# A change to a kernel

A Trainium2 kernel in raw Bass. Each change is traced through the code before it is run; then its result is given, and at the end why.

## The inputs

From the reference program:

~~~python
D_MODEL = 2048
BATCH = 1
SEQ = 256
DEPTH = 1
N_HEADS = 16
HEAD_DIM = 128
D_ATTN = N_HEADS * HEAD_DIM
MOBA_BLOCK = 256
MOBA_TOPK = 3
Q_CHUNK = 16
ROPE_THETA = 500000.0
ROT_DIM = HEAD_DIM // 4
D_RNN = 2048
N_RNN_BLOCKS = 16
RNN_BLOCK = D_RNN // N_RNN_BLOCKS
CONV_WIDTH = 4
LRU_C = 8.0
MEM_LEN = 256
MEM_HEADS = 4
MEM_HEAD_DIM = 128
D_MEM = MEM_HEADS * MEM_HEAD_DIM
D_FF = -(-8 * D_MODEL // (3 * 256)) * 256
IN_WIDTH = 2 * D_RNN + 3 * D_ATTN + 2 * D_MODEL
RMS_EPS = 1e-6
NEG_INF = -1e30
kernel_name = "hawk_moba_gated_hybrid"
_drawn_inputs = setup_inputs
def setup_inputs(seed: int = 0) -> dict:
    key = jax.random.key(seed)
    ks = jax.random.split(key, 32)
    f32 = jnp.float32
    def nrm(k, shape, fan_in):
        return jax.random.normal(k, shape, f32) * (fan_in ** -0.5)
    def gain(k, shape):
        return 1.0 + 0.02 * jax.random.normal(k, shape, f32)
    def bias(k, shape):
        return 0.01 * jax.random.normal(k, shape, f32)
    L = DEPTH
    x = jax.random.normal(ks[0], (BATCH, SEQ, D_MODEL), f32)
    mem = jax.random.normal(ks[1], (BATCH, MEM_LEN, D_MODEL), f32)
    offset = jax.random.randint(ks[2], (BATCH, 1), 0, 1024, dtype=jnp.int32)
    positions = (offset + jnp.arange(SEQ, dtype=jnp.int32)[None, :]).astype(jnp.int32)
    a_init = jax.random.uniform(ks[3], (L, D_RNN), f32, 0.9, 0.999)
    lru_lambda = jnp.log(a_init) - jnp.log1p(-a_init)
    return {
        "x": x,
        "mem": mem,
        "positions": positions,
        "norm_mix_g": gain(ks[4], (L, D_MODEL)),
        "w_in": nrm(ks[5], (L, D_MODEL, IN_WIDTH), D_MODEL),
        "conv_w": nrm(ks[6], (L, CONV_WIDTH, D_RNN), CONV_WIDTH),
        "conv_b": bias(ks[7], (L, D_RNN)),
        "lru_w_a": nrm(ks[8], (L, N_RNN_BLOCKS, RNN_BLOCK, RNN_BLOCK), RNN_BLOCK),
        "lru_b_a": bias(ks[9], (L, D_RNN)),
        "lru_w_i": nrm(ks[10], (L, N_RNN_BLOCKS, RNN_BLOCK, RNN_BLOCK), RNN_BLOCK),
        "lru_b_i": bias(ks[11], (L, D_RNN)),
        "lru_lambda": lru_lambda,
        "w_rnn_proj": nrm(ks[12], (L, D_RNN, D_MODEL), D_RNN),
        "w_attn_proj": nrm(ks[13], (L, D_ATTN, D_MODEL), D_ATTN),
        "w_mix_out": nrm(ks[14], (L, D_MODEL, D_MODEL), D_MODEL),
        "norm_xq_g": gain(ks[15], (L, D_MODEL)),
        "norm_mem_g": gain(ks[16], (L, D_MODEL)),
        "w_xq": nrm(ks[17], (L, D_MODEL, D_MEM), D_MODEL),
        "w_xkv": nrm(ks[18], (L, D_MODEL, 2 * D_MEM), D_MODEL),
        "w_xo": nrm(ks[19], (L, D_MEM, D_MODEL), D_MEM),
        "norm_ffn_g": gain(ks[20], (L, D_MODEL)),
        "w_ffn_gate": nrm(ks[21], (L, D_MODEL, D_FF), D_MODEL),
        "w_ffn_up": nrm(ks[22], (L, D_MODEL, D_FF), D_MODEL),
        "w_ffn_down": nrm(ks[23], (L, D_FF, D_MODEL), D_FF),
        "norm_final_g": gain(ks[24], (D_MODEL,)),
    }
def setup_inputs(seed=0):
    import zlib
    import numpy as np
    out = dict(_drawn_inputs(seed))
    spreads = {}
    factors = {'norm_mix_g': 7.397,
     'conv_b': 7.219,
     'lru_b_a': 8.0,
     'lru_b_i': 8.0,
     'norm_xq_g': 8.0,
     'norm_mem_g': 8.0,
     'norm_ffn_g': 16.387,
     'norm_final_g': 8.076}
    for name, (base, spread) in spreads.items():
        noise = np.random.default_rng([zlib.crc32(name.encode()), seed]).standard_normal(out[name].shape)
        drawn = base * np.exp(spread * noise) if base else spread * noise
        out[name] = __import__('jax').numpy.asarray(drawn.astype(out[name].dtype))
    for name, factor in factors.items():
        out[name] = (out[name] * factor).astype(out[name].dtype)
    return out
~~~

## The kernel

This version passes the check below. Parts that the changes do not touch are left out, as marked.

~~~python
import numpy as np
import concourse.bass as bass
from concourse import mybir
from contextlib import ExitStack
F32 = mybir.dt.float32
F32R = mybir.dt.float32r
I32 = mybir.dt.int32
ALU = mybir.AluOpType
ACT = mybir.ActivationFunctionType
AX = mybir.AxisListType.X
P = 128
SEQ, D, F, MEM = 256, 2048, 5632, 256
TT = SEQ // P
GW = 512
KG = D // GW
NB = GW // P
KT = D // P
R = 4
LEAD = R
CK = 2
CG = KT // CK
WARM_UP = 4
EPS = 1e-6
ATT_SCALE = float(P) ** -0.5
FA, FB = 6, 5
ROT = 16
IN_COLS = {"xr": 0, "yr": D, "q": 2 * D, "k": 3 * D, "v": 4 * D, "g_rnn": 5 * D, "g_attn": 6 * D}
GELU_C = 0.7978845608028654
TWO_PI = 6.283185307179586
MAGIC = 12582912.0
PI_PARTS = [6.25, 0.03125, 0.0019340515136718750]
PI_PARTS.append(TWO_PI - sum(PI_PARTS))
GROUPS = []
# ... lines 34 to 44 left out
UP_PLAN = "O0 O1 W3 O2 O4 W5 O6 O7".split()
RNN_PLANS = {0: "T0+1 O3 W2 O5 W4 O6 O7".split(), 2: "O0 O1 W2 O3 O5 W4 O6 O7".split()}
KEY_PLAN = "O0 O1 W3 O2 O4 W5 O6 O7".split()
FIRST_UP_PLAN = "O0 O1 O2 O4 W3 O5 O6 O7".split()
DOWN_PLAN = {("a", 0): "O0 O1 O3 W2 O5 O7 W4 O8 W6 O9 O10 O11".split(),
# ... lines 50 to 52 left out
R_SUMS = [int(_step[1:]) for _step in RNN_PLANS[0] if _step[0] == "W"]
K_SUMS = [int(_step[1:]) for _step in KEY_PLAN if _step[0] == "W"]
X_SUMS = [int(_step[1:]) for _step in UP_PLAN if _step[0] == "W"]
F_SUMS = {_part: sorted({int(_step[1:]) for (_of, _j), _plan in DOWN_PLAN.items() if _of == _part for _step in _plan if _step[0] == "W"})
          for _part in ("a", "b")}
N0, GI, END, KIND, STEPS = {}, {}, {}, {}, {}
def steps_of(plan):
    steps = []
    for step in plan:
        if step[0] == "T":
            kps = [int(kp) for kp in step[1:].split("+")]
            steps += [("O", kp, half) for half in range(2) for kp in kps]
            continue
        kp = int(step[1:])
        steps += [("O", kp, 0), ("O", kp, 1)] if step[0] == "O" else [("A", kp, 0), ("B", kp, 1), ("C", kp, None), ("D", kp, None)]
    return steps
PLACED = []
# ... lines 70 to 95 left out
CHUNKS = _n
OPENING = [(_name, _c) for _c in range(CG) for _name in ("g_rnn", "xr")]
END["g_rnn", 0] = len(OPENING) - 1
LOADED = [_n for _n in range(CHUNKS) if KIND.get(_n) not in ("C", "D")]
LOAD_OF = {_n: _load for _load, _n in enumerate(LOADED)}
SUMMED = {_kind: sorted(_n for _n in KIND if KIND[_n] == _kind) for _kind in "CD"}
SUM_OF = {_n: _w + 1 for _kind in "CD" for _w, _n in enumerate(SUMMED[_kind])}
FIRST_SUM = {_first: next((_kp for _kind, _kp, _ in _steps if _kind == "A"), None) for _first, _steps in STEPS.items()}
def last_sum(first):
    kinds = [kind for kind, _, _ in STEPS[first]]
    return len(kinds) - 1 - kinds[::-1].index("D") if "D" in kinds else None
LAST_HALVES = [slice(D - GW, D - GW // 2), slice(D - GW // 2, D)]
OUT_PARTS = [slice(0, GW), slice(GW, D - GW), slice(D - GW, D)]
CW, CB, BA, BI, LAM = 0, 4, 5, 6, 7
def build(nc, dram):
    ctx = ExitStack()
    with ctx:
        sems = {}
        def sem(name):
            if name not in sems:
                sems[name] = ctx.enter_context(nc.semaphore(name))
            return sems[name]
        K1 = 1024
        total = 207 * K1
        ctx.enter_context(nc.sbuf_tensor("arena", [P, total], mybir.dt.uint8))
        arena = nc.sbuf_base - total
        top = [0]
        def region(size):
            top[0] += size
            assert top[0] <= total
            return arena + top[0] - size
        def at(name, offset, shape, dt=F32):
            return nc.alloc_sbuf_tensor_at(name, [P] + shape, dt, offset=offset)
        def new(name, shape, dt=F32):
            size = 4 * int(np.prod(shape))
            return at(name, region((size + 31) // 32 * 32), shape, dt)
# ... lines 132 to 136 left out
        U, V, G, S = region(32 * K1), region(32 * K1), region(16 * K1), region(16 * K1)
# ... lines 138 to 166 left out
        fold = at("fold", S, [2, TT, GW])
# ... lines 168 to 171 left out
        STAGE = [region(4 * K1), region(4 * K1)]
        ks_hi = at("x_sums_hi", STAGE[0], [2, 4, P], F32R)
        xs_lo = at("x2_sums_lo", STAGE[1], [2, 4, P], F32R)
        stage = [at(f"stage{n}", STAGE[n], [TT, GW]) for n in range(2)]
        silu = stage[0]
        LW = region(8 * K1)
# ... lines 178 to 180 left out
        PAD = region(4 * NB * (4 + SEQ))
# ... lines 182 to 200 left out
        pw, ones, warm = new("minus_half", [TT]), new("ones", [1]), new("unused", [1])
        ss = {n: new("ss_" + n, [TT, KG]) for n in ("x1", "x2")}
        ss["x3"] = new("ss_x3", [TT, KG + 1])
        ss.update({n: new("ss_" + n, [TT]) for n in ("x", "mem")})
        var = {n: new("var_" + n, [TT]) for n in ss}
        rstd = {n: new("rstd_" + n, [TT]) for n in ss}
        hrstd = {n: new("hrstd_" + n, [TT]) for n in ss}
        base = new("var_base", [TT])
        mem_parts = new("mem_parts", [TT, 2])
        silu_scale = new("silu_scale", [TT])
        smax, nmax = new("smax", [TT, NB]), new("nmax", [TT, NB])
        psum_, rsum = new("prob_sum", [TT, NB]), new("prob_rsum", [TT, NB])
        gps = [ctx.enter_context(nc.psum_tensor(f"group{p}", [P, TT, GW], F32)) for p in range(2)]
        side = [ctx.enter_context(nc.psum_tensor(f"side{p}", [P, NB, SEQ], F32)) for p in range(2)]
        P7, P6, P1, Q5 = [side[i // 2][:, 2 * (i % 2):2 * (i % 2) + 2, :].rearrange("p a b -> p (a b)") for i in range(4)]
        raw_full = [sem(f"raw_full{s}") for s in range(R)]
        hi_ready = [sem(f"hi_ready{s}") for s in range(R)]
        w_ready = [sem(f"w_ready{s}") for s in range(R)]
        w_used = [sem(f"w_used{s}") for s in range(R)]
        taken = [sem(f"taken{p}") for p in range(2)]
        START = 1
        def slot_of(n):
            return n % R, n // R
        def fold_of(first):
            return kq_fold if first[0] == "k" else fold
        def raw_of(n):
            return LOAD_OF[n] % R, LOAD_OF[n] // R
        def buf_of(g):
            return g % 2, g // 2
        def wait_product(engine, end):
            s, used = slot_of(end - 1)
            engine.wait_ge(w_used[s], START + used + 1)
        def wait_taken(engine, g):
            p, before = buf_of(g)
            engine.wait_ge(taken[p], START + before + 1)
# ... lines 236 to 238 left out
            def load(n, w, row, col):
                s, _ = raw_of(n)
                if LOAD_OF[n] >= R:
                    earlier, used = slot_of(LOADED[LOAD_OF[n] - R])
                    sync.wait_ge(w_ready[earlier], START + used + 1)
                sync.dma_start(raw[:, s], w[row:row + CK * P, col:col + GW].rearrange("(k p) n -> p k n", p=P)).then_inc(raw_full[s], 16)
            def group(n, w, col, rows_=KT, row0=0):
                for c in range(rows_ // CK):
                    load(n + c, w, row0 + c * CK * P, col)
            def pair(first, ws, row0, cols):
                for c, (_, kp, half) in enumerate(STEPS[first]):
                    if half is not None:
                        load(N0[first] + c, ws[half], row0 + kp * CK * P, cols[half])
            def x_pair(c):
                sync.dma_start(xT_in[:, c * CK:(c + 1) * CK, :], dram["x_T"][:, c * CK:(c + 1) * CK, :]).then_inc(sem(f"xT_loaded{c}"), 16)
            w_in = dram["w_in"]
            def in_group(name, j):
                group(N0[name, j], w_in, IN_COLS[name] + j * GW)
# ... lines 257 to 304 left out
        def _(pool):
            G_ = nc.gpsimd
# ... lines 307 to 310 left out
            def then(inst):
                chain[0] += 1
                inst.then_inc(sem("pool_chain"), 1)
                pool.wait_ge(sem("pool_chain"), chain[0])
            def root_of(name):
                pool.wait_ge(sem("var_" + name), 1)
                G_.tensor_tensor(rstd[name][:, :], var[name][:, :], pw[:, :], ALU.pow).then_inc(sem("rstd_" + name), 1)
            def rstd_of_mean(name, value):
                pool.wait_ge(sem(name + "_mean"), value)
                then(G_.tensor_scalar(var[name][:, :], ss[name][:, :], EPS, None, ALU.add))
                then(G_.tensor_tensor(rstd[name][:, :], var[name][:, :], pw[:, :], ALU.pow))
                G_.tensor_scalar(hrstd[name][:, :], rstd[name][:, :], 0.5, None, ALU.mult).then_inc(sem("rstd_" + name), 1)
            def block_params(j):
                if j >= 2:
                    pool.wait_ge(sem("rnn_lo"), j - 1)
                G_.tensor_copy(pj[j % 2][:, 0:BA + 1, :], params[:, 0:BA + 1, j * NB:(j + 1) * NB])
                for row, src in ((BI, half_bi), (LAM, neg_sp4)):
                    last = G_.tensor_copy(pj[j % 2][:, row, :], src[:, j * NB:(j + 1) * NB])
                last.then_inc(sem("pj_ready"), 1)
# ... lines 330 to 351 left out
            then(G_.tensor_tensor(rstd["mem"][:, :], var["mem"][:, :], pw[:, :], ALU.pow))
            G_.tensor_scalar(hrstd["mem"][:, :], rstd["mem"][:, :], 0.5, None, ALU.mult).then_inc(sem("rstd_mem"), 1)
            for j in range(KG):
                cols = slice(j * GW, (j + 1) * GW)
# ... lines 356 to 364 left out
            for tt in range(TT):
                pool.wait_ge(sem("var_x3"), tt + 1)
                G_.tensor_tensor(rstd["x3"][:, tt:tt + 1], var["x3"][:, tt:tt + 1], pw[:, 0:1], ALU.pow).then_inc(sem("rstd_x3"), 1)
        @block.tensor
        def _(pe):
            for signal in w_used:
                pe.sem_inc(signal, START)
            def products(out, h, l, s, k, start, stop):
                nc.tensor.matmul(out, h, whi[:, s, k, :], start=start, stop=False)
                nc.tensor.matmul(out, h, wlo[:, s, k, :], start=False, stop=False)
                return nc.tensor.matmul(out, l, whi[:, s, k, :], start=False, stop=stop)
            def gemm_of(stage, j, xh, xl, tiles=KT, last=None):
                p, before = buf_of(GI[stage, j])
                for c in range(tiles // CK if last is None else last):
# ... lines 379 to 425 left out
            def transpose(src, dst, done):
                for k in range(NB):
                    for tt in range(TT):
                        last = nc.tensor.transpose(dst[:, k, tt * P:(tt + 1) * P], src[:, tt, k * P:(k + 1) * P], ident)
                last.then_inc(sem(done), 1)
            def yr_T(j):
                wait_taken(pe, GI["yr", j])
                pe.wait_ge(sem("r_z"), j + 1)
                transpose(rtok, side[0], "yr_T")
# ... lines 435 to 558 left out
            def merge_T(j):
                pe.wait_ge(sem("merged"), j + 1)
                transpose(stage[j % 2], side[j % 2], "merged_T")
            def res_T(name, g, j):
                wait_taken(pe, g)
                transpose(xres[:, :, j * GW:(j + 1) * GW], side[j % 2], name + "_T")
# ... lines 565 to 643 left out
            def inner_T(i):
                pe.wait_ge(sem("inner_tok"), i)
                transpose(stage[0], side[0], "inner_T")
            sums_made, inners = 3, 0
# ... lines 648 to 698 left out
        def _(act):
            def splits(n, count):
                for c in range(count):
                    yield c
                    m = n + c + LEAD
                    if m < CHUNKS:
                        s, used = slot_of(m)
                        if m in LOAD_OF:
                            r, turn = raw_of(m)
                            src = raw[:, r]
                            act.wait_ge(raw_full[r], 16 * (turn + 1))
                        else:
                            src = w_sums[:, "CD".index(KIND[m])]
                            act.wait_ge(sem("sum_" + KIND[m]), SUM_OF[m])
                        ks = slice(1, 2) if KIND.get(m) == "B" else slice(0, CK)
                        act.wait_ge(w_used[s], START + used)
                        nc.scalar.activation(whi[:, s, ks], src[:, ks], ACT.Copy).then_inc(hi_ready[s], 1)
            def evac(g, end, dst, scale, func):
                p, _ = buf_of(g)
                wait_product(act, end)
                for tt in range(TT):
                    last = nc.scalar.activation(dst[tt], gps[p][:, tt, :], func, scale=scale[:, tt:tt + 1])
                last.then_inc(taken[p], 1)
            def toks(x):
                return [x[:, tt, :] for tt in range(TT)]
            def copy(dst, src, ready, value, done):
                act.wait_ge(sem(ready), value)
                nc.scalar.activation(dst, src, ACT.Copy).then_inc(sem(done), 1)
            def gained_hi(src, gain, dst_hi, j, ready, value, done, signal_after=()):
                act.wait_ge(sem(ready), value)
                for b in range(NB):
                    kt = j * NB + b
                    last = nc.scalar.activation(dst_hi[:, kt, :], src[:, b, :], ACT.Copy, scale=gains[:, gain, kt:kt + 1])
                    if b == NB - 1 or b in signal_after:
                        last.then_inc(sem(done), 1)
            made = [0, 0]
            def sums_hi(dst, src):
                made[1] += 1
                act.wait_ge(sem("sums"), made[1])
                nc.scalar.activation(dst, src, ACT.Copy).then_inc(sem("sums_hi"), 1)
            def first_fold(first, c):
                if last_sum(first) is not None and c == last_sum(first) + 1:
                    wait_product(act, N0[first] + c)
                    nc.scalar.activation(fold_of(first)[:, 0, 0, :], P1, ACT.Copy).then_inc(sem("fold_copied"), 1)
            squared = [0]
            def squares(src, name, j):
                if squared[0]:
                    act.wait_ge(sem("squared"), squared[0])
                for tt in range(TT):
                    last = nc.scalar.activation(junk[:, tt, :], src[:, tt, j * GW:(j + 1) * GW], ACT.Square, accum_out=ss[name][:, tt, j:j + 1])
                last.then_inc(sem("squared"), 1)
                squared[0] += 1
            def first_hi(s):
                act.wait_ge(raw_full[s], 16)
                nc.scalar.activation(whi[:, s], raw[:, s], ACT.Copy).then_inc(hi_ready[s], 1)
            def x_hi(c):
                act.wait_ge(sem(f"xT_loaded{c}"), 16)
                for kt in range(c * CK, (c + 1) * CK):
                    last = nc.scalar.activation(xhi[:, kt, :], xT_in[:, kt, :], ACT.Copy, scale=gains[:, 0, kt:kt + 1])
                last.then_inc(sem("x_hi"), 1)
# ... lines 759 to 766 left out
            for k, (loaded, value, done) in enumerate(((sem("first_loaded"), 32, sem("first_hi")), (raw_full[0], 16, hi_ready[0]))):
                act.wait_ge(loaded, value)
                if k == 1:
                    act.wait_ge(sem("xT_loaded0"), 16)
                nc.scalar.activation(xhi[:, k, :], xT_in[:, k, :], ACT.Copy, scale=gains[:, 0, k:k + 1]).then_inc(sem("x_hi"), 1)
                nc.scalar.activation(whi[:, 0, k, :], raw[:, 0, k, :], ACT.Copy).then_inc(done, 1)
            for n in range(1, R):
# ... lines 774 to 776 left out
            def x_square(quarter):
                q = slice(quarter * NB, (quarter + 1) * NB)
                nc.scalar.activation(x_sq[:, q, :], xT_in[:, q, :], ACT.Square).then_inc(sem("x_squared"), 1)
            def evac_in(stage, j, dst, scale, func):
                evac(GI[stage, j], END[stage, j], dst, scale, func)
            def rnn_tail(c, j):
# ... lines 783 to 795 left out
                if c == 3:
                    act.wait_ge(sem("one_less_a2"), j + 1)
                    nc.scalar.activation(root[:, :, :], root[:, :, :], ACT.Sqrt, scale=-0.25).then_inc(sem("root"), 1)
                if c == 4:
                    act.wait_ge(sem("gelu_arg"), j + 1)
                    nc.scalar.activation(gelu[:, :, :], gelu[:, :, :], ACT.Tanh, scale=GELU_C * 0.044715).then_inc(sem("gelu_tanh"), 1)
                if c == 6:
                    act.wait_ge(sem("rnn_val"), j + 1)
                    nc.scalar.activation(vhi[:, j * NB:(j + 1) * NB, :], yT[:, :, :], ACT.Copy, scale=0.5).then_inc(sem("rnn_hi"), 1)
            for j in range(KG):
                for c in splits(N0["g_rnn", j], CG):
# ... lines 807 to 817 left out
                for c in splits(N0["xr", j], CG):
# ... lines 819 to 824 left out
                    if j == 0 and c == 5:
                        act.wait_ge(sem("x_sums"), 1)
                        nc.scalar.activation(ss["x"][:, :], side[1][:, 0, 0:TT], ACT.Copy, scale=1.0 / D).then_inc(sem("x_mean"), 1)
                    if c == (7 if j == 0 else 0):
                        if j == 0:
                            act.wait_ge(sem("rstd_x"), 1)
                        evac_in("g_rnn", j, [gated[:, tt, j * GW:(j + 1) * GW] for tt in range(TT)], hrstd["x"], ACT.Tanh)
                for c in splits(N0["yr", j], CG):
# ... lines 833 to 854 left out
                    if c == 7:
# ... lines 856 to 858 left out
                        act.wait_ge(sem("r_abs"), j + 1)
                        nc.scalar.activation(rgate[:, :, :], rgate[:, :, :], ACT.Tanh, scale=0.5).then_inc(sem("r_tanh"), 1)
            for c in splits(N0["k", 0], CG):
                rnn_tail(c, KG - 1)
            for q in range(0, KG, 2):
                first = ("rnn_out", q)
                for c in splits(N0[first], len(STEPS[first])):
# ... lines 866 to 868 left out
                    if q == 2 and c == 0:
                        act.wait_ge(sem("angles"), 1)
                        nc.scalar.activation(rope[:, 2], rope[:, 0], ACT.Sin)
                        nc.scalar.activation(rope[:, 3], rope[:, 0], ACT.Sin, scale=0.5).then_inc(sem("sines"), 1)
            def mem_squares(part):
                act.wait_ge(sem("mem_tok_loaded"), 16 * (part + 1))
                nc.scalar.activation(mem_tok[:, :], mem_tok[:, :], ACT.Square, accum_out=mem_parts[:, part // 2, part % 2:part % 2 + 1])\
                    .then_inc(sem("mem_squared"), 1)
            def scaled(x, what, j):
                wait_taken(act, GI[what, j])
                for tt in range(TT):
                    last = nc.scalar.activation(x[:, tt, :], x[:, tt, :], ACT.Copy, scale=rstd["x"][:, tt:tt + 1])
                last.then_inc(sem("kq_scaled"), 1)
# ... lines 882 to 928 left out
            def merge_hi(j):
                act.wait_ge(sem("merged_T"), j + 1)
                nc.scalar.activation(mhi[:, j * NB:(j + 1) * NB, :], side[j % 2][:, :, :], ACT.Copy, scale=0.5).then_inc(sem("merged_hi"), 1)
            for j in range(KG):
                for c in splits(N0["attn_out", j], CG):
# ... lines 934 to 976 left out
                    for half in range(2):
                        two = slice(2 * half, 2 * half + 2)
                        act.wait_ge(sem("cross_o"), half + 1)
                        nc.scalar.activation(chi[:, two, :], side[half][:, 0:NB:2, :], ACT.Copy).then_inc(sem("cross_hi"), 1)
            for j in range(KG):
                for c in splits(N0["cross_out", j], 2):
                    if c == 1 and j >= 1:
                        gained_hi(side[(j - 1) % 2], 3, xhi, j - 1, "x2_T", j, "x2_hi")
                        squares(xres, "x2", j - 1)
            def gate_tanh(first):
                wait_taken(act, GI[first])
                for tt in range(TT):
                    last = nc.scalar.activation(silu[:, tt, :], fold[:, 0, tt, :], ACT.Tanh, scale=hrstd["x2"][:, tt:tt + 1])
                last.then_inc(sem("tanh"), 1)
            def inner_split(kt0, summed):
                made[0] += 1
                act.wait_ge(sem("inner_T"), made[0])
                if summed:
                    nc.scalar.activation(f_in[:, :, :], side[0][:, 0:CK, :], ACT.Copy)
                nc.scalar.activation(inner_hi[:, kt0:kt0 + NB, :], side[0][:, :, :], ACT.Copy).then_inc(sem("inner_hi"), 1)
            for part, groups in (("a", FA), ("b", FB)):
                for j in range(groups):
                    first = ("gate_" + part, j)
                    summed = 2 * (j - 1) in F_SUMS[part]
                    for c in splits(N0[first], len(STEPS[first])):
                        first_fold(first, c)
                        if (part, j) == ("a", 0):
                            if c == 2:
                                gained_hi(side[1], 3, xhi, KG - 1, "x2_T", KG, "x2_hi")
                                squares(xres, "x2", KG - 1)
                            if c == 1:
                                sums_hi(xs_hi[:, :, :, :], x_sum[:, :, :, :])
                        if j > 0:
                            if c == 0:
                                gate_tanh(("gate_" + part, j - 1))
                            if c == 3:
                                inner_split((j - 1) * NB, summed)
                            if c == 5 and summed:
                                sums_hi(fs_hi[:, F_SUMS[part].index(2 * (j - 1))], f_sum[:, :, :])
                for q in range(0, KG if part == "a" else KG // 2, 2):
                    first = ("down_" + part, q)
                    for c in splits(N0[first], len(STEPS[first])):
                        first_fold(first, c)
                        if c == 0 and q == 0:
                            gate_tanh(("gate_" + part, groups - 1))
                        if c == 3 and q == 0:
                            inner_split((groups - 1) * NB, False)
            first = ("down_b", KG // 2)
            count = len(STEPS[first])
            for c in splits(N0[first], count):
                first_fold(first, c)
                if c == 1:
                    wait_taken(act, GI["down_b", 1])
                    squares(xres, "x3", 0)
# ... lines 1031 to 1037 left out
            for tt in range(TT):
# ... lines 1039 to 1043 left out
                cols = OUT_PARTS[1]
                nc.scalar.activation(xres[:, tt, cols], xres[:, tt, cols], ACT.Copy, scale=rstd["x3"][:, tt:tt + 1]).then_inc(sem("out_middle"), 1)
                act.wait_ge(sem("out_middle"), tt + 1)
                act.dma_start(dram["out"][tt * P:(tt + 1) * P, cols], xres[:, tt, cols]).then_inc(sem("out_stored"), 16)
        @block.vector
        def _(dve):
            V_ = nc.vector
            for signal in (*w_ready, *taken):
                dve.sem_inc(signal, START)
            def splits(n, count):
                for c in range(count):
                    yield c
                    m = n + c + LEAD
                    if m < CHUNKS:
                        s, used = slot_of(m)
                        if KIND.get(m) == "A":
                            weight_sums(m)
                        ks = slice(1, 2) if KIND.get(m) == "B" else slice(0, CK)
                        src = raw[:, raw_of(m)[0]] if m in LOAD_OF else w_sums[:, "CD".index(KIND[m])]
                        dve.wait_ge(hi_ready[s], used + 1)
                        V_.tensor_tensor(wlo[:, s, ks], src[:, ks], whi[:, s, ks].bitcast(F32), ALU.subtract).then_inc(w_ready[s], 1)
# ... lines 1065 to 1080 left out
            def then(inst):
                chain[0] += 1
                inst.then_inc(sem("vector_chain"), 1)
                dve.wait_ge(sem("vector_chain"), chain[0])
            def marked(inst):
                chain[0] += 1
                inst.then_inc(sem("vector_chain"), 1)
                return chain[0]
            marks = {}
            def gained_lo(src, gain, hi, lo, j, name):
                dve.wait_ge(sem(name + "_hi"), j + 1)
                for b in range(NB):
                    kt = j * NB + b
                    last = V_.scalar_tensor_tensor(lo[:, kt, :], src[:, b, :], gains[:, gain, kt:kt + 1], hi[:, kt, :].bitcast(F32), ALU.mult, ALU.subtract)
                last.then_inc(sem(name + "_lo"), 1)
            def variance(name):
                dve.wait_ge(sem("squared"), KG * ORDER[name])
                then(V_.tensor_reduce(var[name][:, :], ss[name][:, :, :], AX, ALU.add))
                V_.tensor_scalar(var[name][:, :], var[name][:, :], 1.0 / D, EPS, ALU.mult, ALU.add).then_inc(sem("var_" + name), 1)
            ORDER = {"x1": 1, "x2": 2, "x3": 3}
            def halve(name):
                dve.wait_ge(sem("rstd_" + name), 1)
                then(V_.tensor_scalar(hrstd[name][:, :], rstd[name][:, :], 0.5, None, ALU.mult))
                then(V_.tensor_tensor(silu_scale[:, :], hrstd[name][:, :], rstd[name][:, :], ALU.mult))
            def lo_prologue():
                dve.wait_ge(sem("params_loaded"), 16)
                then(V_.tensor_scalar(sp[:, 1, :], params[:, LAM, :], -1.0, None, ALU.mult))
                V_.tensor_scalar(sp[:, 2, :], sp[:, 1, :], 0.0, -4.0, ALU.max, ALU.mult)
                V_.tensor_tensor(sp[:, 0, :], params[:, LAM, :], sp[:, 1, :], ALU.min).then_inc(sem("neg_abs_lam"), 1)
                V_.tensor_scalar(half_bi[:, :], params[:, BI, :], 0.5, None, ALU.mult)
                def first_lo(s):
                    dve.wait_ge(hi_ready[s], 1)
                    V_.tensor_tensor(wlo[:, s], raw[:, s], whi[:, s].bitcast(F32), ALU.subtract).then_inc(w_ready[s], 1)
                for k, (hi, lo) in enumerate(((sem("first_hi"), sem("first_lo")), (hi_ready[0], w_ready[0]))):
                    dve.wait_ge(sem("x_hi"), k + 1)
                    V_.scalar_tensor_tensor(xlo[:, k, :], xT_in[:, k, :], gains[:, 0, k:k + 1], xhi[:, k, :].bitcast(F32), ALU.mult, ALU.subtract)\
                        .then_inc(sem("x_lo"), 1)
                    dve.wait_ge(hi, 1)
                    V_.tensor_tensor(wlo[:, 0, k, :], raw[:, 0, k, :], whi[:, 0, k, :].bitcast(F32), ALU.subtract).then_inc(lo, 1)
                for n in range(1, R):
                    if n == 2:
                        x_lo(1)
                    first_lo(n)
                dve.wait_ge(sem("exp_lam"), 1)
                e, w, w2 = sp[:, 1, :], sp[:, 0, :], sp[:, 3, :]
                then(V_.tensor_scalar(w, e, 2.0, None, ALU.add))
                then(V_.reciprocal(w2, w))
                then(V_.tensor_tensor(w, e, w2, ALU.mult))
                V_.tensor_tensor(w2, w, w, ALU.mult).then_inc(sem("series_arg"), 1)
            def x_lo(c):
                dve.wait_ge(sem("x_hi"), c + 2)
                for kt in range(c * CK, (c + 1) * CK):
                    last = V_.scalar_tensor_tensor(xlo[:, kt, :], xT_in[:, kt, :], gains[:, 0, kt:kt + 1], xhi[:, kt, :].bitcast(F32), ALU.mult, ALU.subtract)
                last.then_inc(sem("x_lo"), 1)
            def rnn_tail(c, j):
# ... lines 1136 to 1148 left out
                if c == 4:
                    dve.wait_ge(sem("vector_chain"), marks["ix"])
                    dve.wait_ge(sem("root"), j + 1)
                    then(V_.tensor_tensor(igate[:, :, :], igate[:, :, :], root[:, :, :], ALU.mult))
# ... lines 1153 to 1155 left out
                if c == 5:
                    dve.wait_ge(sem("gelu_tanh"), j + 1)
                    then(V_.scalar_tensor_tensor(yT[:, :, :], gelu[:, :, :], 1.0, yT[:, :, :], ALU.add, ALU.mult))
                    dve.wait_ge(sem("vector_chain"), marks["scanned"])
                    V_.tensor_tensor(yT[:, :, :], yT[:, :, :], conv[:, :, :], ALU.mult).then_inc(sem("rnn_val"), 1)
                if c == 7:
# ... lines 1162 to 1164 left out
            def add_squares(dst, src, squares_in):
                dve.wait_ge(sem("x_squared"), squares_in)
                then(V_.tensor_tensor(x_sq[:, dst, :], x_sq[:, dst, :], x_sq[:, src, :], ALU.add))
            made = [0, 0, 0, 0]
            def sums_of(dst, src):
                A11, A21, A12, A22 = src[..., 0, 0:P], src[..., 0, P:2 * P], src[..., 1, 0:P], src[..., 1, P:2 * P]
                then(V_.tensor_tensor(dst[..., 0, :], A21, A22, ALU.subtract))
                V_.tensor_tensor(dst[..., 2, :], A21, A11, ALU.subtract)
                then(V_.tensor_tensor(dst[..., 1, :], A11, dst[..., 0, :], ALU.subtract))
                V_.tensor_tensor(dst[..., 3, :], A12, dst[..., 1, :], ALU.subtract).then_inc(sem("sums"), 1)
            def sums_lo(dst, src, hi):
                made[2] += 1
                dve.wait_ge(sem("sums_hi"), made[2])
                V_.tensor_tensor(dst, src, hi.bitcast(F32), ALU.subtract).then_inc(sem("sums_lo"), 1)
            def fold_rest(first, c):
                at_, fold = last_sum(first), fold_of(first)
                if at_ is not None and c == at_ + 1:
                    made[3] += 1
                    dve.wait_ge(sem("fold_copied"), made[3])
                    wait_product(dve, N0[first] + c)
                    then(V_.tensor_tensor(fold[:, 1, 0, :], fold[:, 0, 0, :], P6, ALU.subtract))
                    then(V_.tensor_tensor(fold[:, 0, 1, :], fold[:, 1, 0, :], P7, ALU.subtract))
                if at_ is not None and c == at_ + 2:
                    V_.tensor_tensor(fold[:, 1, 1, :], Q5, fold[:, 0, 1, :], ALU.subtract)
                    then(V_.tensor_tensor(fold[:, 1, 0, :], Q5, fold[:, 1, 0, :], ALU.subtract))
                    dve.sem_inc(sem("folded"), 1)
            def join(first, half, end):
                p, _ = buf_of(GI[first] + half)
                fold = fold_of(first)
                wait_product(dve, end)
                if last_sum(first) is None:
                    V_.tensor_copy(fold[:, half], gps[p][:, :, :]).then_inc(taken[p], 1)
                else:
                    V_.tensor_tensor(fold[:, half], fold[:, half], gps[p][:, :, :], ALU.add).then_inc(taken[p], 1)
            V_.memset(xTp[:, :, :], 0.0).then_inc(sem("pad_zero"), 1)
            lo_prologue()
# ... lines 1201 to 1258 left out
            def gate_rnn(q, half):
                if q == 0 and half == 0:
                    for i in range(KG - 2, KG):
                        wait_taken(dve, GI["g_rnn", i])
                cols = slice((q + half) * GW, (q + half + 1) * GW)
                wait_taken(dve, GI["rnn_out", q + half])
                marks["gated"] = marked(V_.scalar_tensor_tensor(gated[:, :, cols], gated[:, :, cols], 1.0, fold[:, half], ALU.add, ALU.mult))
# ... lines 1266 to 1281 left out
            def rotate(x, what, j):
# ... lines 1283 to 1294 left out
                V_.tensor_tensor(x1, rt[:, 0], rt[:, 1], ALU.subtract)
                V_.tensor_tensor(x2, rt[:, 2], rt[:, 3], ALU.add).then_inc(sem(what + "_rot"), 1)
            for j in range(KG):
                if j == 0:
                    for c in splits(N0["q", j], CG):
# ... lines 1300 to 1303 left out
                        if c == 4:
                            dve.wait_ge(sem("vector_chain"), marks["gated"])
                            picked = [x[:, :, :].rearrange("p (j b) t -> p j b t", b=NB)[:, 1:3, 2:4, :].bitcast(F32) for x in (xhi, xlo)]
                            then(V_.tensor_tensor(both[:, :, :, :], picked[0], picked[1], ALU.add))
# ... lines 1308 to 1318 left out
                for c in splits(N0["v", j], CG):
# ... lines 1320 to 1323 left out
                    if c == 5:
# ... lines 1325 to 1327 left out
                        V_.tensor_tensor(prob[:, :, P:3 * P], side[1][:, :, :], mask.unsqueeze(1).to_broadcast([P, NB, 2 * P]), ALU.add)\
                            .then_inc(sem("vector_chain"), 1)
                        chain[0] += 1
                        marks["masked"] = chain[0]
                    if c == 7:
                        dve.wait_ge(sem("vector_chain"), marks["masked"])
                        V_.tensor_reduce(smax[:, 0, :], prob[:, :, 0:P], AX, ALU.max)
                        then(V_.tensor_reduce(smax[:, 1, :], prob[:, :, P:3 * P], AX, ALU.max))
# ... lines 1336 to 1347 left out
            def merge(j):
                p, before = buf_of(GI["attn_out", j])
                cols = slice(j * GW, (j + 1) * GW)
                wait_product(dve, END["attn_out", j])
                wait_taken(dve, GI["g_attn", KG - 1])
                V_.scalar_tensor_tensor(stage[j % 2][:, :, :], sig_attn[:, :, cols], 1.0, gps[p][:, :, :], ALU.add, ALU.mult).then_inc(taken[p], 1)
                dve.wait_ge(taken[p], START + before + 1)
                V_.tensor_tensor(stage[j % 2][:, :, :], stage[j % 2][:, :, :], gated[:, :, cols], ALU.add).then_inc(sem("merged"), 1)
            def merge_lo(j):
                kts = slice(j * NB, (j + 1) * NB)
                dve.wait_ge(sem("merged_hi"), j + 1)
                V_.scalar_tensor_tensor(mlo[:, kts, :], side[j % 2][:, :, :], 0.5, mhi[:, kts, :].bitcast(F32), ALU.mult, ALU.subtract)\
                    .then_inc(sem("merged_lo"), 1)
            def add_group(g, end, j):
                p, _ = buf_of(g)
                cols = slice(j * GW, (j + 1) * GW)
                wait_product(dve, end)
                V_.tensor_tensor(xres[:, :, cols], xres[:, :, cols], gps[p][:, :, :], ALU.add).then_inc(taken[p], 1)
# ... lines 1366 to 1390 left out
            for c in splits(N0["mem_v", 0], CG):
# ... lines 1392 to 1405 left out
                if c == 6:
                    wait_product(dve, END["mem_v", 0])
                    p, _ = buf_of(GI["mem_v", 0])
                    for half in (slice(0, GW // 2), slice(GW // 2, GW)):
                        V_.tensor_scalar(vtok[:, 1, half], gps[p][:, 1, half], rstd["mem"][:, 1:2], None, ALU.mult).then_inc(sem("cv1"), 1)
                    dve.wait_ge(sem("cv0"), 1)
                    dve.sem_inc(taken[p], 1)
                if c == 7:
                    for half in range(2):
                        two = slice(2 * half, 2 * half + 2)
                        dve.wait_ge(sem("cross_hi"), half + 1)
                        V_.tensor_tensor(clo[:, two, :], side[half][:, 0:NB:2, :], chi[:, two, :].bitcast(F32), ALU.subtract).then_inc(sem("cross_lo"), 1)
            for j in range(KG):
                for c in splits(N0["cross_out", j], 2):
                    if c == 1 and j >= 1:
                        gained_lo(side[(j - 1) % 2], 3, xhi, xlo, j - 1, "x2")
                    if c == 1:
                        add_group(GI["cross_out", j], END["cross_out", j], j)
            def gate_silu():
                made[0] += 1
                dve.wait_ge(sem("tanh"), made[0])
                marks["silu"] = marked(V_.scalar_tensor_tensor(silu[:, :, :], silu[:, :, :], 1.0, fold[:, 0], ALU.add, ALU.mult))
            def inner_tok():
                dve.wait_ge(sem("vector_chain"), marks["silu"])
                for tt in range(TT):
                    last = V_.scalar_tensor_tensor(stage[0][:, tt, :], fold[:, 1, tt, :], silu_scale[:, tt:tt + 1], silu[:, tt, :], ALU.mult, ALU.mult)
                last.then_inc(sem("inner_tok"), 1)
            def inner_rest(kt0):
                made[1] += 1
                dve.wait_ge(sem("inner_hi"), made[1])
                V_.tensor_tensor(inner_lo[:, kt0:kt0 + NB, :], side[0][:, :, :], inner_hi[:, kt0:kt0 + NB, :].bitcast(F32), ALU.subtract)\
                    .then_inc(sem("inner_lo"), 1)
            for part, groups in (("a", FA), ("b", FB)):
                for j in range(groups):
                    first = ("gate_" + part, j)
                    summed = 2 * (j - 1) in F_SUMS[part]
                    count = len(STEPS[first])
                    for c in splits(N0[first], count):
                        fold_rest(first, c)
                        if (part, j) == ("a", 0):
                            if c == 3:
                                gained_lo(side[1], 3, xhi, xlo, KG - 1, "x2")
                                variance("x2")
                                halve("x2")
                            if c == 0:
                                dve.wait_ge(sem("x2_lo"), KG - 1)
                                picked = [x[:, :, :].rearrange("p (j b) t -> p j b t", b=NB)[:, 1:3, 2:4, :].bitcast(F32) for x in (xhi, xlo)]
                                then(V_.tensor_tensor(both[:, :, :, :], picked[0], picked[1], ALU.add))
                                sums_of(x_sum, both)
                            if c == 2:
                                sums_lo(xs_lo[:, :, :, :], x_sum[:, :, :, :], xs_hi[:, :, :, :])
                        if j > 0:
                            if c == 0:
                                gate_silu()
                                inner_tok()
                            if c == 3:
                                inner_rest((j - 1) * NB)
                            if c == 4 and summed:
                                sums_of(f_sum, f_in)
                            if c == 6 and summed:
                                w = F_SUMS[part].index(2 * (j - 1))
                                sums_lo(fs_lo[:, w], f_sum[:, :, :], fs_hi[:, w])
                        if c == count - 2:
                            join(first, 0, END[first])
                        if c == count - 1:
                            join(first, 1, END["up_" + part, j])
                for q in range(0, KG if part == "a" else KG // 2, 2):
                    first = ("down_" + part, q)
                    count = len(STEPS[first])
                    for c in splits(N0[first], count):
                        fold_rest(first, c)
                        if c == 0 and q == 0:
                            gate_silu()
                            inner_tok()
                        if c == 3 and q == 0:
                            inner_rest((groups - 1) * NB)
                        if last_sum(first) is not None and c in (last_sum(first) + 3, last_sum(first) + 4):
                            tt = c - last_sum(first) - 3
                            cols = xres[:, tt, q * GW:(q + 2) * GW].rearrange("p (h n) -> p h n", h=2)
                            if c == count - 1:
                                wait_taken(dve, GI["down_" + part, q])
                            then(V_.tensor_tensor(cols, cols, fold[:, :, tt, :], ALU.add))
                        if c >= count - 2:
                            h = c - (count - 2)
                            add_group(GI["down_" + part, q + h], END["down_" + part, q + h], q + h)
            def gained(j):
                dve.wait_ge(sem("gain_final_loaded"), 16)
                dve.wait_ge(sem("squared"), 2 * KG + j + 1)
                cols = slice(j * GW, (j + 1) * GW)
                V_.tensor_tensor(xres[:, :, cols], xres[:, :, cols], gain_final[:, cols].unsqueeze(1).to_broadcast([P, TT, GW]), ALU.mult)\
                    .then_inc(sem("gained"), 1)
# ... lines 1497 to 1533 left out
NAMES = ["x", "mem", "positions", "norm_mix_g", "w_in", "conv_w", "conv_b", "lru_w_a", "lru_b_a", "lru_w_i", "lru_b_i",
         "lru_lambda", "w_rnn_proj", "w_attn_proj", "w_mix_out", "norm_xq_g", "norm_mem_g", "w_xq", "w_xkv", "w_xo",
         "norm_ffn_g", "w_ffn_gate", "w_ffn_up", "w_ffn_down", "norm_final_g"]
PARAMS = ["conv_b", "lru_b_a", "lru_b_i", "lru_lambda", "norm_mix_g", "norm_xq_g", "norm_mem_g", "norm_ffn_g"]
def constants():
    c = np.zeros((P, 3 * P + ROT), np.float32)
    c[:, 0:P] = np.eye(P)
    c[:, 2 * P:3 * P] = np.where(np.arange(P)[None, :] > np.arange(P)[:, None], -1e30, 0.0)
    c[:, 3 * P:] = np.power(np.float32(500000.0), -np.arange(ROT, dtype=np.float32) / np.float32(ROT))
    return c
def kernel(**inputs):
# ... lines 1545 to 1561 left out
    for name, a in arrays.items():
        tensors[name[3:]] = nc.dram_tensor(name, a.shape, mybir.dt.from_np(a.dtype), kind="ExternalInput").ap()
    tensors["out"] = nc.dram_tensor("out", (SEQ, D), F32, kind="ExternalOutput").ap()
# ... lines 1565 to 1568 left out
~~~

## The check

Each version is built for the chip and then run in the instruction-level simulator with its race detector on. The run must end, and the outputs must be finite and agree with the reference within bounds. A version can fail by a data race, a semaphore race, a deadlock, NaN or inf, wrong values, a read of memory that it has not written, or a refusal by the build. The simulator fills memory that was never written with NaN and refuses most reads of bytes that still belong to an earlier tile.

## Change 1, to the kernel above

~~~diff
--- before.py
+++ after.py
@@ -207,7 +207,6 @@
         hrstd = {n: new("hrstd_" + n, [TT]) for n in ss}
         base = new("var_base", [TT])
         mem_parts = new("mem_parts", [TT, 2])
-        silu_scale = new("silu_scale", [TT])
         smax, nmax = new("smax", [TT, NB]), new("nmax", [TT, NB])
         psum_, rsum = new("prob_sum", [TT, NB]), new("prob_rsum", [TT, NB])
         gps = [ctx.enter_context(nc.psum_tensor(f"group{p}", [P, TT, GW], F32)) for p in range(2)]
@@ -983,11 +982,12 @@
                     if c == 1 and j >= 1:
                         gained_hi(side[(j - 1) % 2], 3, xhi, j - 1, "x2_T", j, "x2_hi")
                         squares(xres, "x2", j - 1)
-            def gate_tanh(first):
+            def gate_silu(first):
                 wait_taken(act, GI[first])
+                act.wait_ge(sem("rstd_x2"), 1)
                 for tt in range(TT):
-                    last = nc.scalar.activation(silu[:, tt, :], fold[:, 0, tt, :], ACT.Tanh, scale=hrstd["x2"][:, tt:tt + 1])
-                last.then_inc(sem("tanh"), 1)
+                    last = nc.scalar.activation(silu[:, tt, :], fold[:, 0, tt, :], ACT.Silu, scale=rstd["x2"][:, tt:tt + 1])
+                last.then_inc(sem("silu"), 1)
             def inner_split(kt0, summed):
                 made[0] += 1
                 act.wait_ge(sem("inner_T"), made[0])
@@ -1008,7 +1008,7 @@
                                 sums_hi(xs_hi[:, :, :, :], x_sum[:, :, :, :])
                         if j > 0:
                             if c == 0:
-                                gate_tanh(("gate_" + part, j - 1))
+                                gate_silu(("gate_" + part, j - 1))
                             if c == 3:
                                 inner_split((j - 1) * NB, summed)
                             if c == 5 and summed:
@@ -1018,7 +1018,7 @@
                     for c in splits(N0[first], len(STEPS[first])):
                         first_fold(first, c)
                         if c == 0 and q == 0:
-                            gate_tanh(("gate_" + part, groups - 1))
+                            gate_silu(("gate_" + part, groups - 1))
                         if c == 3 and q == 0:
                             inner_split((groups - 1) * NB, False)
             first = ("down_b", KG // 2)
@@ -1098,10 +1098,6 @@
                 then(V_.tensor_reduce(var[name][:, :], ss[name][:, :, :], AX, ALU.add))
                 V_.tensor_scalar(var[name][:, :], var[name][:, :], 1.0 / D, EPS, ALU.mult, ALU.add).then_inc(sem("var_" + name), 1)
             ORDER = {"x1": 1, "x2": 2, "x3": 3}
-            def halve(name):
-                dve.wait_ge(sem("rstd_" + name), 1)
-                then(V_.tensor_scalar(hrstd[name][:, :], rstd[name][:, :], 0.5, None, ALU.mult))
-                then(V_.tensor_tensor(silu_scale[:, :], hrstd[name][:, :], rstd[name][:, :], ALU.mult))
             def lo_prologue():
                 dve.wait_ge(sem("params_loaded"), 16)
                 then(V_.tensor_scalar(sp[:, 1, :], params[:, LAM, :], -1.0, None, ALU.mult))
@@ -1421,14 +1417,12 @@
                         gained_lo(side[(j - 1) % 2], 3, xhi, xlo, j - 1, "x2")
                     if c == 1:
                         add_group(GI["cross_out", j], END["cross_out", j], j)
-            def gate_silu():
+            def inner_tok():
                 made[0] += 1
-                dve.wait_ge(sem("tanh"), made[0])
-                marks["silu"] = marked(V_.scalar_tensor_tensor(silu[:, :, :], silu[:, :, :], 1.0, fold[:, 0], ALU.add, ALU.mult))
-            def inner_tok():
-                dve.wait_ge(sem("vector_chain"), marks["silu"])
+                dve.wait_ge(sem("silu"), made[0])
+                dve.wait_ge(sem("rstd_x2"), 1)
                 for tt in range(TT):
-                    last = V_.scalar_tensor_tensor(stage[0][:, tt, :], fold[:, 1, tt, :], silu_scale[:, tt:tt + 1], silu[:, tt, :], ALU.mult, ALU.mult)
+                    last = V_.scalar_tensor_tensor(stage[0][:, tt, :], fold[:, 1, tt, :], rstd["x2"][:, tt:tt + 1], silu[:, tt, :], ALU.mult, ALU.mult)
                 last.then_inc(sem("inner_tok"), 1)
             def inner_rest(kt0):
                 made[1] += 1
@@ -1446,7 +1440,6 @@
                             if c == 3:
                                 gained_lo(side[1], 3, xhi, xlo, KG - 1, "x2")
                                 variance("x2")
-                                halve("x2")
                             if c == 0:
                                 dve.wait_ge(sem("x2_lo"), KG - 1)
                                 picked = [x[:, :, :].rearrange("p (j b) t -> p j b t", b=NB)[:, 1:3, 2:4, :].bitcast(F32) for x in (xhi, xlo)]
@@ -1456,7 +1449,6 @@
                                 sums_lo(xs_lo[:, :, :, :], x_sum[:, :, :, :], xs_hi[:, :, :, :])
                         if j > 0:
                             if c == 0:
-                                gate_silu()
                                 inner_tok()
                             if c == 3:
                                 inner_rest((j - 1) * NB)
@@ -1475,7 +1467,6 @@
                     for c in splits(N0[first], count):
                         fold_rest(first, c)
                         if c == 0 and q == 0:
-                            gate_silu()
                             inner_tok()
                         if c == 3 and q == 0:
                             inner_rest((groups - 1) * NB)
~~~

### Trace

1. The hunks in order.
 - `silu_scale` ([TT], padded to 32 bytes) is no longer allocated; the tensors after it move down.
 - ACT's `gate_tanh` becomes `gate_silu`: an added wait on `rstd_x2`, Silu in place of Tanh, scale `rstd["x2"]`, semaphore `silu` in place of `tanh`; it reads `fold[:, 0]` and writes `silu` = `stage[0]`.
 - Two ACT call sites are renamed.
 - `halve` is deleted, with its wait on `rstd_x2` and its writes of `hrstd["x2"]` and `silu_scale`.
 - DVE's `gate_silu` is deleted, with `marks["silu"]`; `inner_tok` now waits on `silu` and `rstd_x2`, and no longer on `vector_chain`.
 - The call `halve("x2")` goes, and two DVE calls of `gate_silu()` go.

2. Space and names. The allocation shrinks by 32 bytes a partition, so no limit is approached. The semaphore `tanh` is replaced by `silu`, so the count is the same. `hrstd["x2"]` loses its printed writer and its printed readers together. Whether a left-out line calls `halve` again cannot be seen; its only printed call is the x2 one.

3. Does the arithmetic hold? Old: tanh(g·r/2), then (tanh+1)·g, then times u·(r·r/2), which is g·r·sigmoid(g·r)·u·r. New: Silu(r·g)·r·u, the same value. The scale operand is a [P,1] slice as before, and Silu is among the functions the Trainium skill lists for ScalarE. Step closes on the formula; Silu's fit error is not stated there.

4. Who writes `rstd["x2"]` before ACT reads it? `variance("x2")` ends with `.then_inc(sem("var_x2"), 1)`, and Pool's `root_of` waits for that and increments `rstd_x2`; its x2 call sits in left-out lines, but the old `halve` waited on the same name for 1. ACT's first `gate_silu` is at gate_a j=1, c=0, after its `squares(xres, "x2", KG - 1)` at j=0, c=2; DVE's variance at j=0, c=3 needs those squares. No cycle: DVE reaches it before j=1, and neither Pool nor ACT needs anything from `inner_tok` first. Both consumers wait for 1, so the value is ordered for each.

5. Semaphore counts. ACT increments `silu` once per call: five in part a (j=1..5), one at down_a q=0, four in b, one at down_b q=0, total 11. DVE's `inner_tok` increments `made[0]` at the same places: first trip 1, middle (down_a) 6, last 11. ACT's own `made[0]` is a separate list. The counts agree.

6. Is `stage[0]` ordered? ACT writes it in `gate_silu`, DVE overwrites it in `inner_tok` after `silu`, PE transposes after `inner_tok`, ACT waits `inner_T` in `inner_split` at c=3, before the next `gate_silu`. Each `tt` instruction reads and writes the same elements in place. This closes.

7. Is `fold[:, 0]` ordered? The gate half is written by `join(first, 0, ...)` with `.then_inc(taken[p], 1)`, and ACT does `wait_taken(act, GI[first])`. Its next writers are ACT's own `first_fold`, and DVE's `fold_rest` and `join`, which follow DVE's wait on `silu`. Write after read across engines closes there.

8. Is `fold[:, 1]` ordered? It is written by DVE in `join(first, 1, END["up_" + part, j])` at c=count-1, and read by DVE in `inner_tok` at c=0 of the next list of steps. Its increment goes to the other buffer: `p, _ = buf_of(GI[first] + half)`, so with half 1 it is `taken[1-p]`. ACT's `gate_silu` waits only on `GI[first]`, the half-0 buffer. So `silu` proves the join of half 0 complete and says nothing about half 1.

9. What closed it before? DVE's `gate_silu` was issued after `join(first, 1, ...)` with a `vector_chain` increment, and `inner_tok` waited on `marks["silu"]`. That mark's completion comes behind the join's on the FIFO VectorE queue, so the wait covered the up half too. The change removes both the marked instruction and its wait.

10. Does some other wait between them cover it? Take gate_a j=1 to j=2, n' = the next list's first chunk. At c=count-1: join of half 1; then `splits` resumes with m = n'+3: `dve.wait_ge(hi_ready[s], used+1)` and a `wlo` subtraction. ACT made that `hi` after `w_used` of chunk n'-1, a PE product the join also needs, and after `raw_full`, whose load goes back to `w_ready` of an earlier chunk. None of these comes after the join.
 - `weight_sums(m)` is left out, but under `UP_PLAN` the first four steps are O0, O0, O1, O1, so index 3 is not KIND "A" and it is not called there. At down_a q=0 the first six steps are O.
 - `fold_rest` at c=0 acts only at `last_sum + 1` or `+ 2`, far later.
 - The wait on `rstd_x2` for 1 depends on the variance at j=0, c=3, before the join of half 1 at j=0's last step, so it proves nothing about it.
 - PE's wait on `taken[1-p]` for the next up product has no route back to DVE before c=0 of this list.

11. Does program order on DVE suffice? The Trainium skill's VectorE page says the drain does not make a same-engine read after write safe; a semaphore is what orders it. It also says one intervening op removed the stale read as measured, and the `wlo` op does intervene, so silicon may read correctly. But a detector that goes by ordering has no wait to see. The code treats the same shape as needing one: at c == count-1 of the down loop, DVE does `wait_taken(dve, GI["down_" + part, q])` on its own `add_group` of the previous step, with a `wlo` op in between too; `merge` also waits on its own `taken[p]`.

12. The remaining same-engine pair, ACT writing `silu` and DVE reading it, is covered by `silu` for both tt, since the increment is on the last instruction of the FIFO ScalarE.

13. Weighing. Values, counts, space and the scale's source all close. What remains is `fold[:, 1]`: the up-half join's write and `inner_tok`'s read on VectorE have lost the only wait that ordered them, first met at gate_a j=1, c=0. That is independent of schedule. The forecast is a data race report there; the doubt is whether the detector lets the intervening instruction on the same engine pass.

Verdict before the run: it fails with a data race (chance of passing: 14 in 100).

### Result

The version failed with a data race.

~~~text
RaceCondition: Single-core race (core 0)
READ(fold_86) without proper synchronization with prior op WRITE(fold_86) which is DVE instruction #815, but this READ is only synchronized with DVE instructions through #813.
Prior Instruction I-14660 : DVE TensorTensor wait:S[w_used1]>=99 out=[dt.float32@fold_86_set+1024:[[2048, 128], [1, 1024]]] in=[dt.float32@fold_86_set+1024:[[2048, 128], [1, 1024]], dt.float32@group0_set:[[1024, 128], [1, 1024]]] op=AluOpType.add  update:S[taken0]++1
Current Instruction I-14665 : DVE TensorScalarPtr wait:S[rstd_x2]>=1 out=[dt.float32@stage0_94_set:[[1024, 128], [1, 512]]] in=[dt.float32@fold_86_set+1024:[[2048, 128], [1, 512]], dt.float32@rstd_x2_135_set:[[2, 128], [1, 1]], dt.float32@stage0_94_set:[[1024, 128], [1, 512]]] op0=AluOpType.mult reverse0=False op1=AluOpType.mult reverse1=False apply_transpose=False is_tensor_scalar_addr=False is_scalar_tensor_tensor=True is_tensor_tensor_scan=False negate_second_output=False 
~~~

## Trying a fix

Steps 8 to 10 found it: I-14660 is the up-half `join` writing `fold[:, 1]` from `group0` and incrementing `taken0`; I-14665 is the first `inner_tok` read, synchronized only through #813. `inner_tok` must wait for that `taken` increment at both call sites.

~~~diff
--- before.py
+++ after.py
@@ -1418,6 +1418,7 @@
                     if c == 1:
                         add_group(GI["cross_out", j], END["cross_out", j], j)
-            def inner_tok():
+            def inner_tok(first):
                 made[0] += 1
+                wait_taken(dve, GI[first] + 1)
                 dve.wait_ge(sem("silu"), made[0])
                 dve.wait_ge(sem("rstd_x2"), 1)
@@ -1450,5 +1451,5 @@
                         if j > 0:
                             if c == 0:
-                                inner_tok()
+                                inner_tok(("gate_" + part, j - 1))
                             if c == 3:
                                 inner_rest((j - 1) * NB)
@@ -1468,5 +1469,5 @@
                         fold_rest(first, c)
                         if c == 0 and q == 0:
-                            inner_tok()
+                            inner_tok(("gate_" + part, groups - 1))
                         if c == 3 and q == 0:
                             inner_rest((groups - 1) * NB)
~~~

`GI[first] + 1` is the group number that `join` uses for half 1, so the wait counts exactly its increment. That increment is already issued on VectorE, so no deadlock arises, and the next increment of that semaphore is issued by VectorE after the wait. No count or space changes. The remaining risk is a later fault that the stopped run hid, such as the values that Silu gives; it looks small. Chance of passing: 91 in 100.

The patched version passed the check.

The run confirms that ordering `inner_tok` after the up-half `join` removes the race, and that the Silu form agrees with the reference within the bounds; the patched version was not run on a chip. The patch cures the fault: each call waits for the increment of the very `join` whose half it reads, and the whole change stays. No other printed place needs mending. The wait at down q=0 was not tested alone.

## Why change 1 failed

The rule comes from the message and from the Trainium skill's VectorE page: in the check, a read after a write on VectorE needs a wait that reaches the write, or an explicit drain between the two. Before the change that wait was the one on `marks["silu"]`, whose instruction was issued after the up-half `join`. For the chip it is unclear: the Trainium skill's VectorE page reports that one intervening DVE op removed the stale read, and a `wlo` subtraction is issued between the two here.

The trace in hindsight. The verdict was right, and by the real cause. Steps 8 and 9 decided it: half 1 goes to the other `taken`, and the removed wait on `marks["silu"]` had covered the join.

Recounted: 5 + 1 + 4 + 1 = 11 calls, with values 1, 6 and 11 as given. The space changes by minus 32 bytes a partition. Under `UP_PLAN` the first four steps are O0, O0, O1, O1. One wording is false: step 12 calls ACT writing `silu` and DVE reading it a same-engine pair, but the pair crosses engines; its conclusion, that the semaphore `silu` orders it, holds.

Steps 2 and 4 rested on left-out lines for other callers of `halve` and for Pool's `root_of` call. The patched version was built and ran to its end with both consumers waiting on `rstd_x2`, so that increment does arrive. Its pass also bears out step 3 on the values, within the check's bounds. The doubt in step 13, whether an intervening instruction satisfies the detector, is settled: it does not.

To carry over. When a change deletes an instruction whose completion mark a later instruction waited on, list every earlier access that this wait also covered and that conflicts with what comes after it, and check that the waits that are left reach each one, half by half where two semaphores share the work.
